# A change to a kernel

A Trainium2 kernel in raw Bass for eight cores. Each change is traced through the code before it is run; then its result is given, and at the end why.

## The reference

~~~python
import math
import jax, jax.numpy as jnp
from jax import lax
import numpy as np
D_MODEL = 1024
BATCH = 4
SEQ = 8192
DEPTH = 1
HEAD_DIM = 64
HEADS_PER_GROUP = 4
DILATED_PATTERNS = ((128, 1), (512, 4), (2048, 16))
N_GROUPS_A = 3
N_HEADS_A = N_GROUPS_A * HEADS_PER_GROUP
ATTN_WIDTH = N_HEADS_A * HEAD_DIM
ATTN_OUT_WIDTH = HEADS_PER_GROUP * HEAD_DIM
ALIBI_SPAN = 8.0
MASK_VALUE = -1e30
CONV_WIDTH = 768
CONV_K = 3
N_BRANCHES = 2
IN_COLS = 3 * ATTN_WIDTH + 3 * CONV_WIDTH + N_BRANCHES * D_MODEL
N_EXPERT_GROUPS = 4
EXPERTS_PER_GROUP = 8
N_EXPERTS = N_EXPERT_GROUPS * EXPERTS_PER_GROUP
TOP_K_WITHIN = 2
EXPERT_FF = 512
RMS_EPS = 1e-6
kernel_name = "hybrid_dilated_attn_shortconv_hmoe_encoder"
def rmsnorm(x, g):
    xf = x.astype(jnp.float32)
    y = xf * lax.rsqrt(jnp.mean(xf * xf, axis=-1, keepdims=True) + RMS_EPS) * g.astype(jnp.float32)
    return y.astype(x.dtype)
def alibi_slopes(n):
    return np.array([2.0 ** (-ALIBI_SPAN * (i + 1) / n) for i in range(n)], dtype=np.float32)
def dilated_window_attention(q, k, v, window, dilation, slopes):
    B, S, H, E = q.shape
    half = window // (2 * dilation)
    blk = half
    L = S // dilation
    nblk = -(-L // blk)
    Lp = nblk * blk
    def strided(a):
        return a.reshape(B, L, dilation, H, E).transpose(0, 2, 1, 3, 4)
    qs = jnp.pad(strided(q), ((0, 0), (0, 0), (0, Lp - L), (0, 0), (0, 0)))
    qs = qs.reshape(B, dilation, nblk, blk, H, E)
    def neighbours(a):
        ap = jnp.pad(strided(a), ((0, 0), (0, 0), (blk, Lp - L + blk), (0, 0), (0, 0)))
        return jnp.concatenate(
            [ap[:, :, s * blk:s * blk + Lp].reshape(B, dilation, nblk, blk, H, E) for s in range(3)],
            axis=3)
    ks = neighbours(k)
    vs = neighbours(v)
    scores = jnp.einsum('bdnqhe,bdnkhe->bdnhqk', qs, ks).astype(jnp.float32) * (E ** -0.5)
    qi = jnp.arange(blk)[:, None]
    kc = jnp.arange(3 * blk)[None, :]
    delta = kc - blk - qi
    key_pos = jnp.arange(nblk)[:, None, None] * blk - blk + kc[None]
    valid = (jnp.abs(delta) <= half)[None] & (key_pos >= 0) & (key_pos < L)
    dist = (jnp.abs(delta) * dilation).astype(jnp.float32)
    scores = scores - slopes.astype(jnp.float32)[:, None, None] * dist
    scores = jnp.where(valid[:, None], scores, MASK_VALUE)
    m = jnp.max(scores, axis=-1, keepdims=True)
    p = jnp.exp(scores - m)
    denom = jnp.sum(p, axis=-1, keepdims=True)
    out = jnp.einsum('bdnhqk,bdnkhe->bdnqhe', p, vs.astype(jnp.float32))
    out = out / jnp.moveaxis(denom, 3, 4)
    lse = jnp.moveaxis((m + jnp.log(denom))[..., 0], 3, 4)
    out = out.reshape(B, dilation, Lp, H, E)[:, :, :L].transpose(0, 2, 1, 3, 4).reshape(B, S, H, E)
    lse = lse.reshape(B, dilation, Lp, H)[:, :, :L].transpose(0, 2, 1, 3).reshape(B, S, H)
    return out, lse
def dilated_attention_mixer(q, k, v):
    B, S, _ = q.shape
    shp = (B, S, N_GROUPS_A, HEADS_PER_GROUP, HEAD_DIM)
    q, k, v = q.reshape(shp), k.reshape(shp), v.reshape(shp)
    slopes = jnp.asarray(alibi_slopes(N_HEADS_A).reshape(N_GROUPS_A, HEADS_PER_GROUP))
    outs, lses = [], []
    for g, (window, dilation) in enumerate(DILATED_PATTERNS):
        o, l = dilated_window_attention(q[:, :, g], k[:, :, g], v[:, :, g], window, dilation, slopes[g])
        outs.append(o)
        lses.append(l)
    outs = jnp.stack(outs, axis=0)
    w = jax.nn.softmax(jnp.stack(lses, axis=0), axis=0)
    merged = jnp.sum(w[..., None] * outs, axis=0)
    return merged.reshape(B, S, ATTN_OUT_WIDTH).astype(q.dtype)
def short_conv_mixer(b_gate, c_gate, x_in, conv_w):
    u = c_gate * x_in
    kern = conv_w.astype(u.dtype)[:, None, :]
    conv = lax.conv_general_dilated(u, kern, window_strides=(1,), padding=((CONV_K // 2, CONV_K // 2),),
                                    dimension_numbers=('NWC', 'WIO', 'NWC'), feature_group_count=CONV_WIDTH)
    return b_gate * conv
def hierarchical_moe(h, w_route_group, b_route_group, w_route_expert, b_route_expert, w1, w3, w2):
    B, S, D = h.shape
    t = h.reshape(B * S, D)
    coarse = (t @ w_route_group).astype(jnp.float32) + b_route_group.astype(jnp.float32)
    fine = (t @ w_route_expert).astype(jnp.float32) + b_route_expert.astype(jnp.float32)
    fine = fine.reshape(-1, N_EXPERT_GROUPS, EXPERTS_PER_GROUP)
    p_group = jax.nn.softmax(coarse, axis=-1)
    g_idx = lax.top_k(coarse, 1)[1][:, 0]
    pg = jnp.take_along_axis(p_group, g_idx[:, None], axis=1)[:, 0]
    fine_sel = jnp.take_along_axis(fine, g_idx[:, None, None], axis=1)[:, 0]
    p_exp = jax.nn.softmax(fine_sel, axis=-1)
    top_vals, top_idx = lax.top_k(p_exp, TOP_K_WITHIN)
    gate_w = pg[:, None] * top_vals / jnp.sum(top_vals, axis=-1, keepdims=True)
    expert_id = g_idx[:, None] * EXPERTS_PER_GROUP + top_idx
    combine = jnp.sum(jax.nn.one_hot(expert_id, N_EXPERTS, dtype=jnp.float32) * gate_w[..., None], axis=1)
    combine = combine.astype(t.dtype)
    out = jnp.zeros_like(t)
    for e in range(N_EXPERTS):
        hid = jax.nn.silu(t @ w1[e]) * (t @ w3[e])
        out = out + combine[:, e:e + 1] * (hid @ w2[e])
    return out.reshape(B, S, D)
def setup_inputs(seed: int = 0) -> dict:
    key = jax.random.key(seed)
    ks = jax.random.split(key, 20)
    f32 = jnp.float32
    D = D_MODEL
    def nrm(k, shape, fan_in):
        return jax.random.normal(k, shape, f32) * (fan_in ** -0.5)
    return {
        "x": jax.random.normal(ks[0], (BATCH, SEQ, D), f32),
        "norm_mix_g": 1.0 + 0.02 * jax.random.normal(ks[1], (DEPTH, D), f32),
        "w_in": nrm(ks[2], (DEPTH, D, IN_COLS), D),
        "b_gate": 0.01 * jax.random.normal(ks[3], (DEPTH, N_BRANCHES * D), f32),
        "conv_w": nrm(ks[4], (DEPTH, CONV_K, CONV_WIDTH), CONV_K),
        "w_attn_out": nrm(ks[5], (DEPTH, ATTN_OUT_WIDTH, D), ATTN_OUT_WIDTH),
        "w_conv_out": nrm(ks[6], (DEPTH, CONV_WIDTH, D), CONV_WIDTH),
        "w_out": nrm(ks[7], (DEPTH, D, D), D),
        "norm_ffn_g": 1.0 + 0.02 * jax.random.normal(ks[8], (DEPTH, D), f32),
        "w_route_group": nrm(ks[9], (DEPTH, D, N_EXPERT_GROUPS), D),
        "b_route_group": 0.01 * jax.random.normal(ks[10], (DEPTH, N_EXPERT_GROUPS), f32),
        "w_route_expert": nrm(ks[11], (DEPTH, D, N_EXPERTS), D),
        "b_route_expert": 0.01 * jax.random.normal(ks[12], (DEPTH, N_EXPERTS), f32),
        "w1": nrm(ks[13], (DEPTH, N_EXPERTS, D, EXPERT_FF), D),
        "w3": nrm(ks[14], (DEPTH, N_EXPERTS, D, EXPERT_FF), D),
        "w2": nrm(ks[15], (DEPTH, N_EXPERTS, EXPERT_FF, D), EXPERT_FF),
        "norm_final_g": 1.0 + 0.02 * jax.random.normal(ks[16], (D,), f32),
    }
def reference(x, norm_mix_g, w_in, b_gate, conv_w, w_attn_out, w_conv_out, w_out, norm_ffn_g,
              w_route_group, b_route_group, w_route_expert, b_route_expert, w1, w3, w2, norm_final_g):
    B, S, D = x.shape
    split_at = [ATTN_WIDTH, 2 * ATTN_WIDTH, 3 * ATTN_WIDTH,
                3 * ATTN_WIDTH + CONV_WIDTH, 3 * ATTN_WIDTH + 2 * CONV_WIDTH, 3 * ATTN_WIDTH + 3 * CONV_WIDTH]
    for l in range(DEPTH):
        h = rmsnorm(x, norm_mix_g[l])
        proj = h @ w_in[l]
        q, k, v, bg, cg, xin, gate_logits = jnp.split(proj, split_at, axis=-1)
        y_a = dilated_attention_mixer(q, k, v) @ w_attn_out[l]
        y_b = short_conv_mixer(bg, cg, xin, conv_w[l]) @ w_conv_out[l]
        gates = jax.nn.sigmoid(gate_logits + b_gate[l]).reshape(B, S, N_BRANCHES, D)
        merged = gates[:, :, 0] * y_a + gates[:, :, 1] * y_b
        x = x + merged @ w_out[l]
        h2 = rmsnorm(x, norm_ffn_g[l])
        x = x + hierarchical_moe(h2, w_route_group[l], b_route_group[l], w_route_expert[l],
                                 b_route_expert[l], w1[l], w3[l], w2[l])
    return rmsnorm(x, norm_final_g)
~~~

## The kernel

This version passes the check below. Parts that the changes do not touch are left out, as marked.

~~~python
import numpy as np
from contextlib import ExitStack
import concourse.bass as bass
import concourse.mybir as mybir
from concourse.bass_utils import run_bass_kernel_spmd
F32 = mybir.dt.float32
BF16 = mybir.dt.bfloat16
I32 = mybir.dt.int32
AF = mybir.ActivationFunctionType
ALU = mybir.AluOpType
AX = mybir.AxisListType
D = 1024
U = 2048
HALO = 1024
EXT = U + 2 * HALO
NT_EXT = EXT // 128
NT_OWN = U // 128
DIL = (1, 4, 16)
NVT = (17, 20, 32)
VT_OFF = (0, 17, 37)
NVT_ALL = 69
NE = 32
FF = 512
IN_COLS = 6656
N_CORES = 8
SEQ = 8192
MASKV = -30000.0
NTOK = 2 * U
# ... lines 29 to 37 stand in the diff
    return r * (NVT[g] // DIL[g]) + kt
ENG = {"pe": "PE", "sp": "SP"}
class Late:
    def __init__(self, fn):
# ... lines 42 to 48 left out
class Buf:
    __slots__ = ("name", "w", "r", "sem", "cnt", "bar")
    def __init__(self, name, bar=True):
        self.name = name
        self.bar = bar
        self.w = None
        self.r = {}
        self.sem = None
        self.cnt = 0
class Sched:
    CE = ("pe", "act", "dve", "pool")
    ALL = ("pe", "act", "dve", "pool", "sp")
    def __init__(self, nc, es):
# ... lines 62 to 64 left out
        self.esem = {e: es.enter_context(nc.semaphore("es_" + e)) for e in self.CE}
# ... lines 66 to 72 left out
    def _wait(self, eng, ev):
        if ev is None:
            return
        sem, val = ev
        if eng == "pe" and sem is self.esem["pe"]:
            return
        key = id(sem)
# ... lines 80 to 82 left out
        self.prog[eng].append(("w", None, sem, val))
# ... lines 84 to 90 left out
    def _commit(self, ev, reads, writes):
        sem, val = ev
        for b in reads:
            b.r[id(sem)] = ev
# ... lines 95 to 97 left out
    def op(self, eng, fns, reads=(), writes=()):
        self._deps(eng, reads, writes)
        if not isinstance(fns, (list, tuple)):
            fns = [fns]
        calls = [f(REC) for f in fns]
        for c in calls[:-1]:
            self.prog[eng].append(("i", c, None, 0))
        self.ecnt[eng] += 1
        sem = self.esem[eng]
        self.prog[eng].append(("i", calls[-1], sem, 1))
        ev = (sem, self.ecnt[eng])
        self._commit(ev, reads, writes)
        self.ninstr += len(fns)
        return ev
    def dma(self, q, fn, reads=(), writes=(), sembuf=None):
        self._deps(q, reads, writes)
        b = sembuf
        if b.sem is None:
            if b.name in self.semcache:
                old = self.semcache[b.name]
                b.sem, b.cnt = old.sem, old.cnt
                self.dma_bufs.remove(old)
            else:
                b.sem = self.es.enter_context(self.nc.semaphore("ds%d" % self.nsem))
                self.nsem += 1
            self.semcache[b.name] = b
            self.dma_bufs.append(b)
        b.cnt += 16
        self.prog[q].append(("i", fn(REC), b.sem, 16))
        ev = (b.sem, b.cnt)
        self._commit(ev, reads, writes)
        return ev
    def replay(self, eng, e):
        for kind, c, sem, inc in self.prog[eng]:
            if kind == "w":
                e.wait_ge(sem, inc)
            elif kind == "f":
                c(e)
            else:
# ... lines 137 to 149 left out
                if sem is not None:
                    ins.then_inc(sem, inc)
# ... lines 152 to 156 left out
    def run(self, eng, fn, reads=()):
        self._deps(eng, reads, ())
        self.prog[eng].append(("f", fn, None, 0))
    def barrier(self):
        for e in self.ALL:
            for x in self.CE:
                if self.ecnt[x] > 0:
                    self._wait(e, (self.esem[x], self.ecnt[x]))
        for b in self.dma_bufs:
            if b.bar:
                for e in self.ALL:
                    self._wait(e, (b.sem, b.cnt))
def build_nc(NU):
    nc = bass.Bass("TRN2", target_bir_lowering=False)
    es_outer = ExitStack()
    with es_outer as es:
        S = Sched(nc, es)
        def din(name, shape):
            return nc.dram_tensor(name, list(shape), F32, kind="ExternalInput").ap()
        x_d = din("x", [NU, EXT, D])
        kb_d = din("kbias", [128, NU * NVT_ALL])
# ... lines 178 to 180 left out
        g1_d = din("norm_mix_g", [128, 8])
        bg_d = din("b_gate", [128, 16])
        cw_d = din("conv_w", [128, 18])
# ... lines 184 to 186 left out
        g2_d = din("norm_ffn_g", [128, 8])
        wrg_d = din("w_route_group", [D, 4])
        brg_d = din("b_route_group", [4])
        wre_d = din("w_route_expert", [D, NE])
        bre_d = din("b_route_expert", [NE])
        wexp_d = din("w_experts", [NE, 128, WROW])
# ... lines 193 to 199 stand in the diff
        x1_d = nc.dram_tensor("x1_rows", [NTOK, D], F32).ap()
        y_d = nc.dram_tensor("y_rows", [NSLOT_T * 128, D], F32).ap()
        out_d = nc.dram_tensor("out", [NU * U, D], F32, kind="ExternalOutput").ap()
        def sb(name, shape, dt):
# ... lines 204 to 210 stand in the diff
        cwcol = sb("cwcol", [128, 6, 3], F32)
        br_bc = sb("br_bc", [128, 36], F32)
        kbias = sb("kbias_sb", [128, NU * NVT_ALL], F32)
        stat_a = sb("stat_a", [128, 64], F32)
        stat_b = sb("stat_b", [128, 64], F32)
        stat_c = sb("stat_c", [128, 64], F32)
        wr_bf = sb("wr_bf", [128, 8, 36], BF16)
        mhalf = sb("mhalf", [128, 1], F32)
        b_const = Buf("const")
        b_constp = Buf("constp")
# ... lines 221 to 225 left out
        def view(off, shape, dt):
            n = 1
            for s_ in shape[1:]:
                n *= s_
            esz = 2 if dt == BF16 else 4
            nb = n * esz
            assert off % 4 == 0 and nb % 4 == 0 and off + nb <= ARENA, (off, nb)
            ap = arena[:, off // 4:(off + nb) // 4]
            if dt != F32:
                ap = ap.bitcast(dt)
            if len(shape) == 3:
                ap = ap.rearrange("p (a b) -> p a b", a=shape[1])
            elif len(shape) == 4:
                ap = ap.rearrange("p (a b c) -> p a b c", a=shape[1], b=shape[2])
            return ap
        KB = 1024
        banks = [es.enter_context(nc.psum_tensor("bank%d" % i, [128, 512], F32)) for i in range(8)]
# ... lines 243 to 260 stand in the diff
            S.op("act", lambda e: e.activation(out=sq_ap, in_=src_ap, func=AF.Square, accum_out=ca),
                 reads=src_bufs, writes=[sq_buf, st])
        def norm_rstd(si):
            st = b_stat[si % 64]
            ca = stat_a[:, si % 64:si % 64 + 1]
            cb = stat_b[:, si % 64:si % 64 + 1]
# ... lines 267 to 273 stand in the diff
            cc = stat_c[:, si % 64:si % 64 + 1]
            S.op("act", lambda e: e.activation(out=xn_ap, in_=src_ap, func=AF.Identity, scale=cc),
                 reads=src_bufs + [st], writes=[xn_buf])
            pt = bank_bf(pbank)
            S.op("pe", [lambda e, c=c: e.transpose(out=pt[:, c, :], in_=xn_ap[:, c * 128:(c + 1) * 128], identity=ident_bf[:, :])
                        for c in range(8)], reads=[xn_buf, b_constp], writes=[pb[pbank]])
# ... lines 280 to 282 left out
        pc = [0]
        def precast(n):
            if pc[0] >= 3 * NE:
                return
            S._wait("pool", (S.esem["pe"], S.ecnt["pe"]))
            while n > 0 and pc[0] < 3 * NE:
                ex, j = divmod(pc[0], 3)
                pc[0] += 1
                n -= 1
                js = slice(j * 4096, (j + 1) * 4096)
                S.dma("pool", lambda e, ex=ex, js=js: e.dma_start(out=wb_d[ex][:, js], in_=wexp_d[ex][:, js]), sembuf=b_wb)
            b_wb.w = (b_wb.sem, b_wb.cnt)
# ... lines 295 to 301 stand in the diff
            xts = [view(64 * KB + i * 4 * KB, [128, D], F32) for i in range(NXS)]
            b_xt = [Buf("xt%d" % i) for i in range(NXS)]
            xns = [view(96 * KB + i * 2 * KB, [128, D], BF16) for i in range(2)]
            b_xn = [Buf("xn%d" % i) for i in range(2)]
            sq = view(100 * KB, [128, D], BF16)
            b_sq = Buf("sq")
            def p1_dma(t):
                S.dma("sp", lambda e: e.dma_start(out=xts[t % NXS], in_=x_d[u, t * 128:(t + 1) * 128, :]),
# ... lines 310 to 315 stand in the diff
            b_wqkv = [Buf("wqkv_%d" % j) for j in range(3)]
            ab_sb = view(A3 + 12 * KB, [128, 6, 512], F32)
            b_ab = Buf("abias")
            def load_qkv(g):
                for j in range(3):
                    S.dma("pool", lambda e, j=j, g=g: e.dma_start(out=wqkv[:, j, :, :].rearrange("p c n -> p (c n)"), in_=wqkv_d[g][j]),
                          writes=[b_wqkv[j]], sembuf=b_wqkv[j])
# ... lines 323 to 326 left out
            for t in range(NT_EXT):
# ... lines 328 to 334 left out
                if t == NT_EXT - NXS:
                    S.dma("sp", lambda e: e.dma_start(out=ab_sb, in_=abias_d.rearrange("p (a b) -> p a b", a=6)), writes=[b_ab], sembuf=b_ab)
            S.barrier()
            q_sb = view(A1, [128, 2, 2, U], BF16)
            k_sb = view(A1 + 16 * KB, [128, 2, EXT], BF16)
            v_sb = view(A1 + 32 * KB, [128, 32, 256], BF16)
            b_q, b_k, b_v = Buf("q"), Buf("k"), Buf("v")
            S.op("dve", [lambda e: e.memset(q_sb[64:128, :, 0, :], 0.0), lambda e: e.memset(q_sb[0:64, :, 1, :], 0.0)], writes=[b_q])
            acc_od = view(128 * KB, [128, 4, U], F32)
            b_acc_od = Buf("acc_od")
            NSL = 4
            pTs = [view(A3 + i * KB, [128, 512], BF16) for i in range(NSL)]
            Ssb = [view(A3 + 4 * KB + i * 2 * KB, [128, 512], F32) for i in range(NSL)]
            b_pT = [Buf("pT%d" % i) for i in range(NSL)]
# ... lines 349 to 351 left out
            def load_wcv(c):
                S.dma("pool", lambda e: e.dma_start(out=wcv[c % 2].rearrange("p j c n -> p (j c n)"), in_=wcv_d[c]),
                      writes=[b_wcv[c % 2]], sembuf=b_wcv[c % 2])
            pbi = 0
            evac_i = 0
# ... lines 357 to 364 stand in the diff
                    if evac_i % 2 == 0:
                        S.op("act", lambda e: e.copy(out=dst, in_=src), reads=reads, writes=writes)
                    else:
                        S.op("dve", lambda e: e.tensor_copy(out=dst, in_=src), reads=reads, writes=writes)
                for c in range(2):
                    for tb in range(4):
                        bk = pbi % 4
                        pbi += 1
                        t0 = HALO + tb * 512
                        S.op("pe", [lambda e, dc=dc, bk=bk, c=c, t0=t0: e.matmul(banks[bk][:, :], lhsT=wqkv[:, 0, dc, c * 128:(c + 1) * 128],
                                                                              rhs=hT[:, dc, t0:t0 + 512], start=(dc == 0), stop=(dc == 7))
                                    for dc in range(8)], reads=[bw[0], b_hT[t0 // 512]], writes=[pb[bk]])
                        S.op("act", lambda e: e.copy(out=q_sb[0:64, c, 0, tb * 512:(tb + 1) * 512], in_=banks[bk][0:64, :]), reads=[pb[bk]], writes=[b_q])
                        S.op("dve", lambda e: e.tensor_copy(out=q_sb[64:128, c, 1, tb * 512:(tb + 1) * 512], in_=banks[bk][64:128, :]), reads=[pb[bk]], writes=[b_q])
                precast(1)
# ... lines 380 to 398 stand in the diff
                    pair = vlist[i0:i0 + 2]
                    fns = []
                    for pi, (r, kt) in enumerate(pair):
                        s0 = HALO + r + dil * (128 * kt - 64)
                        for dc in range(8):
                            fns.append(lambda e, dc=dc, bk=bk, pi=pi, s0=s0: e.matmul(
# ... lines 405 to 416 left out
                def emit_S(i):
                    r, j, kk = steps[i]
                    kt = j + kk
                    bk = 2 + (i % NSL)
                    ks = HALO + r + dil * (128 * kt - 64) - kbase
                    qs = r + dil * 128 * j
                    fns = []
# ... lines 424 to 428 left out
                    sl = i % NSL
# ... lines 430 to 435 left out
                def emit_rest(i):
                    r, j, kk = steps[i]
                    kt = j + kk
                    sl = i % NSL
                    vl = vt_local(g, r, kt)
                    nb = 6 + ((i // 2) % 2)
                    fns = []
# ... lines 443 to 458 stand in the diff
                        src = banks[nb][:, :].rearrange("p (a b) -> p a b", a=4)
                        if g == 0:
                            S.op("dve", lambda e: e.tensor_copy(out=dst, in_=src), reads=[pb[nb]], writes=[b_acc_od])
                        else:
                            S.op("dve", lambda e: e.tensor_tensor(out=dst, in0=dst, in1=src, op=ALU.add), reads=[pb[nb]], writes=[b_acc_od])
                emit_S(0)
                emit_S(1)
                emit_S(2)
                for i in range(len(steps)):
# ... lines 468 to 474 stand in the diff
            ybT = view(A1, [128, 6, U], BF16)
# ... lines 476 to 493 stand in the diff
            c1_sb = [view(A1 + 24 * KB + i * 2 * KB, [128, 512], F32) for i in range(2)]
            u_sb = [view(A1 + 28 * KB + i * 9 * KB, [128, UW], F32) for i in range(2)]
            b_cg = [Buf("cg%d" % i) for i in range(2)]
# ... lines 497 to 510 stand in the diff
                      writes=[b_bun[sl][2]], sembuf=b_bun[sl][2])
                S.dma("pool", lambda e: e.dma_start(out=wg_b[sl].rearrange("p a c n -> p (a c n)"), in_=wgt_d[dcol]),
                      writes=[b_bun[sl][0]], sembuf=b_bun[sl][0])
            def conv_in(c, tb, it):
# ... lines 515 to 518 left out
                t0 = HALO + tb * 512
# ... lines 520 to 552 left out
            def load_xin(ot):
                S.dma("sp", lambda e: e.dma_start(out=acc[ot % 6], in_=x_d[u, HALO + ot * 128:HALO + (ot + 1) * 128, :]),
                      writes=[b_xin[ot % 6]], sembuf=b_xin[ot % 6])
            load_wcv(1)
            S.dma("pool", lambda e: e.dma_start(out=wout_sb.rearrange("p c n -> p (c n)"), in_=wout_d), writes=[b_wout], sembuf=b_wout)
            its = [(c, tb) for c in range(6) for tb in range(4)]
# ... lines 559 to 572 stand in the diff
            def mcol(tok):
                return tok if tok < 1024 else 3072 + (tok - 1024)
            b_mrg = [Buf("mrg%d" % i) for i in range(4)]
            gts = [view(A1 + 24 * KB + i * 2 * KB, [128, 512], F32) for i in range(4)]
            b_gt = [Buf("gt%d" % i) for i in range(4)]
# ... lines 578 to 589 stand in the diff
                    mc = mcol(tb * 512)
                    ps = 4 * (it4 % 2)
                    gs = 2 * (it4 % 2)
                    it4 += 1
                    bYA, bYB, bG0, bG1 = ps, ps + 1, ps + 2, ps + 3
                    S.op("pe", [lambda e, h=h: e.matmul(banks[bYA][:, :], lhsT=wao_b[sl][:, h, :], rhs=attn_T[:, h, blk],
# ... lines 596 to 617 left out
            S.barrier()
# ... lines 619 to 624 left out
            def p4_wout(ot):
                mc = mcol(ot * 128)
                for half in range(2):
                    bk = (ot % 2) * 2 + half
                    hs = slice(half * 512, (half + 1) * 512)
# ... lines 630 to 634 left out
            def p4_rest(ot):
# ... lines 636 to 638 left out
                S.dma("sp", lambda e: e.dma_start(out=xn_d[r0:r0 + 128, :], in_=xns4[i]), reads=[b_xn4[i]], sembuf=b_xn4[i])
                S.dma("sp", lambda e: e.dma_start(out=x1_d[r0:r0 + 128, :], in_=acc[ot % 6]), reads=[b_xin[ot % 6]], sembuf=b_xin[ot % 6])
            def p4_router(ot):
                bk = 6 + (ot % 2)
# ... lines 643 to 652 left out
            for ot in range(NT_OWN):
                if ot + 3 < NT_OWN:
                    p4_wout(ot + 3)
                if ot + 2 < NT_OWN:
                    norm_sq(acc[(ot + 2) % 6], [b_xin[(ot + 2) % 6]], sq4, b_sq4, ot + 2)
                    norm_rstd(ot + 2)
                p4_rest(ot)
                if ot >= 1:
# ... lines 661 to 670 stand in the diff
        tok_i = view(KEEP + 512, [128, NTK], I32)
        tab_i = view(KEEP + 1024, [128, 4], I32)
        b_slot, b_tok, b_tab, b_gate = Buf("slot"), Buf("tok"), Buf("tab"), Buf("gate")
        off = [0]
        def rv(shape, dt=F32):
            n = 1
            for s_ in shape[1:]:
                n *= s_
            nb = (n * (2 if dt == BF16 else 4) + 63) // 64 * 64
            v = view(off[0], shape, dt)
            off[0] += nb
            return v
        rc = rv([128, RC])
        b_rc = Buf("rc")
        S.dma("sp", lambda e: e.dma_start(out=rc, in_=rc_d[:, :]), writes=[b_rc], sembuf=b_rc)
# ... lines 686 to 695 left out
        def dv(fn, rd=(), wr=None):
            S.op("dve", fn, reads=[b_rc] + list(rd), writes=[b_r] if wr is None else [b_r] + list(wr))
# ... lines 698 to 737 left out
        tokp = rv([128, NTK])
        tokf = rv([128, NTK])
        ge = rv([128, NE])
# ... lines 741 to 747 stand in the diff
        LG = [b_log]
        def bc(ap, n):
            return ap.unsqueeze(2).to_broadcast([128, T, n])
        def first_hot(val, mx, n, cw, scr, dst):
# ... lines 752 to 805 left out
        dv(lambda e: e.tensor_scalar(out=ge, in0=ends, scalar1=pcol, scalar2=None, op0=ALU.is_le))
        dv(lambda e: e.tensor_scalar(out=gm1, in0=ends, scalar1=1.0, scalar2=pcol, op0=ALU.add, op1=ALU.is_le))
        dv(lambda e: e.tensor_reduce(out=ek[:, 0:1], in_=ge, axis=AX.X, op=ALU.add))
        dv(lambda e: e.tensor_reduce(out=ek[:, 1:2], in_=gm1, axis=AX.X, op=ALU.add))
        dv(lambda e: e.tensor_tensor(out=gm1, in0=ge, in1=nem, op=ALU.mult))
# ... lines 811 to 819 stand in the diff
            dv(lambda e, hf=hf: e.tensor_tensor(out=Sv[:, hf * 16:(hf + 1) * 16, :], in0=banks[hf][:, :].rearrange("p (t e) -> p t e", e=NE),
                                                in1=offs.unsqueeze(1).to_broadcast([128, 16, NE]), op=ALU.add), [pb[hf]])
        for kk, Ex in ((0, E1), (1, E2)):
            dv(lambda e, Ex=Ex: e.tensor_tensor(out=SE, in0=Sv, in1=Ex, op=ALU.mult))
            dv(lambda e, kk=kk: e.tensor_reduce(out=slot_f[:, kk, :], in_=SE, axis=AX.X, op=ALU.add))
# ... lines 825 to 831 left out
        for kk, (Bx, Ax) in ((0, (Boh, Aoh)), (1, (Boh2, Aoh2))):
# ... lines 833 to 855 left out
        S.barrier()
# ... lines 857 to 872 left out
        NYS = 4
# ... lines 874 to 877 left out
        def ring_load(j):
            def go(e):
                regs["ld"] = (S.reg(e, "ld_e", tab_i[j:j + 1, 0:1], NE - 1), S.reg(e, "ld_s", tab_i[j:j + 1, 2:3], (RING - 1) * WB, 1024),
                              S.reg(e, "ld_c", tab_i[j:j + 1, 3:4], 1) if j > 0 else None)
            S.run("sp", go, reads=[b_tab])
            S.dma("sp", lambda e: e.dma_start(out=Late(lambda: ring_at(regs["ld"][1], 0, WROW)),
                                              in_=Late(lambda: wb_d[bass.ds(regs["ld"][0], 1)].rearrange("a p n -> p (a n)")),
                                              cond=Late(lambda: regs["ld"][2])),
                  reads=[b_wb], writes=[b_ring[j % RING]], sembuf=b_ring[j % RING])
        def gather(j):
            S.dma("pool", lambda e: e.indirect_dma_start(out=xg[j % NXG], out_offset=None, in_=xn_d,
                                                         in_offset=bass.IndirectOffsetOnAxis(ap=tok_i[:, j:j + 1], axis=0)),
                  reads=[b_tok], writes=[b_xg[j % NXG]], sembuf=b_xg[j % NXG])
# ... lines 891 to 916 left out
        def m_down(j):
            for hf in range(2):
                bk = 4 + 2 * (j % 2) + hf
                S.op("pe", [lambda e, fc=fc, hf=hf, bk=bk: e.matmul(banks[bk][:, :], lhsT=hT2[j % 2][:, fc, :],
                                                                    rhs=Late(lambda: ring_at(regs["pe%d" % (j % 2)], 8192 + fc * 1024 + hf * 512, 512)),
                                                                    start=(fc == 0), stop=(fc == 3)) for fc in range(4)],
                     reads=[b_hT2[j % 2], b_ring[j % RING]], writes=[pb[bk]])
                dst = ys[j % NYS][:, hf * 512:(hf + 1) * 512]
                if hf == 0:
                    S.op("act", lambda e, bk=bk, dst=dst: e.copy(out=dst, in_=banks[bk][:, :]), reads=[pb[bk]], writes=[b_ys[j % NYS]])
                else:
# ... lines 928 to 936 stand in the diff
                gather(j + 3)
            if j < NJ:
                m_A(j)
            if j >= 1:
                m_hT(j - 1)
            if j < NJ:
                m_B(j)
            if j + 1 < NJ:
# ... lines 945 to 952 stand in the diff
        S.dma("sp", lambda e: e.dma_start(out=gF, in_=gf_d.partition_broadcast(128)), writes=[b_gF], sembuf=b_gF)
        NC_ = 6
        yas = [view(4 * KB + i * 4 * KB, [128, D], F32) for i in range(NC_)]
# ... lines 956 to 964 left out
        def c_load(t):
            i = t % NC_
            S.dma("sp", lambda e: e.dma_start(out=xrs[i], in_=x1_d[t * 128:(t + 1) * 128, :]), writes=[b_xr[i]], sembuf=b_xr[i])
            S.dma("pool", lambda e: e.indirect_dma_start(out=yas[i], out_offset=None, in_=y_d,
                                                         in_offset=bass.IndirectOffsetOnAxis(ap=slot_i[:, 0, t:t + 1], axis=0)),
                  reads=[b_slot], writes=[b_ya[i]], sembuf=b_ya[i])
            S.dma("pool", lambda e: e.indirect_dma_start(out=ybs[i], out_offset=None, in_=y_d,
                                                         in_offset=bass.IndirectOffsetOnAxis(ap=slot_i[:, 1, t:t + 1], axis=0)),
                  reads=[b_slot], writes=[b_yb2[i]], sembuf=b_yb2[i])
# ... lines 974 to 984 left out
        for t in range(T):
            if t + 1 < T:
                c_add(t + 1)
            sl = t % 4
            cc = stat_c[:, t:t + 1]
            S.op("dve", lambda e, t=t, sl=sl, cc=cc: e.scalar_tensor_tensor(out=ost[sl], in0=xrs[t % NC_], scalar=cc, in1=gF, op0=ALU.mult, op1=ALU.mult),
                 reads=[b_xr[t % NC_], b_stat[t], b_gF], writes=[b_ost[sl]])
            S.dma("sp", lambda e, t=t, sl=sl: e.dma_start(out=out_d[t * 128:(t + 1) * 128, :], in_=ost[sl]),
                  reads=[b_ost[sl]], sembuf=b_ost[sl])
            if t + NC_ - 1 < T:
                c_load(t + NC_ - 1)
        for b in S.dma_bufs:
            S._wait("sp", (b.sem, b.cnt))
# ... lines 998 to 1020 left out
        for kk in range(2):
# ... lines 1022 to 1027 left out
def key_bias(unit_start, seq_len):
    kb = np.zeros((128, NVT_ALL), dtype=np.float32)
    p = np.arange(128)
    for g in range(3):
        dil = DIL[g]
# ... lines 1033 to 1039 left out
def route_consts():
    rc = np.zeros((128, RC), dtype=np.float32)
    a = np.arange(128)
    rc[:, 0:128] = a[:, None] < a[None, :]
    rc[:, 128:256] = a[None, :]
    rc[:, 256:288] = 128.0 * np.arange(32)
# ... lines 1046 to 1051 stand in the diff
    units_per_seq = Sx // U
    xp = np.zeros((B, Sx + 2 * HALO, D), dtype=np.float32)
    xp[:, HALO:HALO + Sx] = x
    rows = lambda w, c: w.reshape(c, 128, -1).transpose(1, 0, 2)
    con = np.ascontiguousarray
    shared = {k: weights[k] for k in ("w_route_group", "b_route_group", "w_route_expert", "b_route_expert", "norm_final_g")}
# ... lines 1058 to 1067 left out
    we[:, :, 8192:] = weights["w2"].reshape(NE, 4, 128, D).transpose(0, 2, 1, 3).reshape(NE, 128, 4096)
    shared["w_experts"] = we
    shared["norm_mix_g"] = np.ascontiguousarray(weights["norm_mix_g"].reshape(8, 128).T)
    shared["norm_ffn_g"] = np.ascontiguousarray(weights["norm_ffn_g"].reshape(8, 128).T)
    shared["b_gate"] = np.ascontiguousarray(weights["b_gate"].reshape(16, 128).T)
# ... lines 1073 to 1081 stand in the diff
        xs = np.zeros((NU, EXT, D), dtype=np.float32)
        kb = np.zeros((128, NU * NVT_ALL), dtype=np.float32)
        for uu in range(NU):
# ... lines 1085 to 1102 left out
    return np.concatenate(outs, axis=0).reshape(B, Sx, D)
# ... lines 1104 to 1115 left out
~~~

## The check

Each version is built for the chip and then run in the instruction-level simulator with its race detector on. The run must end, and the outputs must be finite and agree with the reference within bounds. A version can fail by a data race, a semaphore race, a deadlock, NaN or inf, wrong values, a read of memory that it has not written, or a refusal by the build. The simulator fills memory that was never written with NaN and refuses most reads of bytes that still belong to an earlier tile.

## Change 1, to the kernel above

~~~diff
--- before.py
+++ after.py
@@ -29,9 +29,9 @@
 NTT = NTOK // 128
 NSLOT_T = 95
 NTK = 96
-RING = 4
+RING = 6
 WROW = 12288
-RC = 128 + 128 + 32 + 4 + 8 + 1
+RC = 128 + 128 + 32 + 4 + 8 + 1 + 5
 def sl_(start, step, n=128):
     return slice(start, start + (n - 1) * step + 1, step)
 def vt_local(g, r, kt):
@@ -193,7 +193,6 @@
         gf_d = din("norm_final_g", [D])
         ident_d = din("ident", [128, 128])
         abias_d = din("abias", [128, 3 * 2 * 4 * 128])
-        shift_d = din("shiftI", [128, 128])
         rc_d = din("rconst", [128, RC])
         wb_d = nc.dram_tensor("w_bf", [NE, 128, WROW], BF16).ap()
         xn_d = nc.dram_tensor("xn_rows", [NTOK, D], BF16).ap()
@@ -204,7 +203,6 @@
             return es.enter_context(nc.sbuf_tensor(name, list(shape), dt))
         ident_bf = sb("ident_bf", [128, 128], BF16)
         ones_bf = sb("ones_bf", [128, 64], BF16)
-        shiftI = sb("shiftI_sb", [128, 128], F32)
         g1col = sb("g1col", [128, 8], F32)
         g2col = sb("g2col", [128, 8], F32)
         bgate = sb("bgate", [128, 16], F32)
@@ -243,18 +241,23 @@
         pb = [Buf("bank%d" % i) for i in range(8)]
         def bank_bf(i):
             return banks[i][:, :].bitcast(BF16).rearrange("p (c n) -> p c n", c=8)
-        S.dma("pool", lambda e: e.dma_start(out=ident_bf[:, :], in_=ident_d[:, :]), writes=[b_constp], sembuf=b_constp)
-        S.dma("sp", lambda e: e.dma_start(out=shiftI[:, :], in_=shift_d[:, :]), writes=[b_const], sembuf=b_const)
-        S.dma("sp", lambda e: e.dma_start(out=g1col[:, :], in_=g1_d[:, :]), writes=[b_const], sembuf=b_const)
-        S.dma("sp", lambda e: e.dma_start(out=g2col[:, :], in_=g2_d[:, :]), writes=[b_const], sembuf=b_const)
-        S.dma("sp", lambda e: e.dma_start(out=bgate[:, :], in_=bg_d[:, :]), writes=[b_const], sembuf=b_const)
-        S.dma("sp", lambda e: e.dma_start(out=cwcol[:, :, :], in_=cw_d.rearrange("p (c k) -> p c k", k=3)), writes=[b_const], sembuf=b_const)
-        S.dma("sp", lambda e: e.dma_start(out=br_bc[:, 0:4], in_=brg_d.partition_broadcast(128)), writes=[b_const], sembuf=b_const)
-        S.dma("sp", lambda e: e.dma_start(out=br_bc[:, 4:36], in_=bre_d.partition_broadcast(128)), writes=[b_const], sembuf=b_const)
-        S.dma("sp", lambda e: e.dma_start(out=kbias[:, :], in_=kb_d[:, :]), writes=[b_const], sembuf=b_const)
-        S.dma("pool", lambda e: e.dma_start(out=wr_bf[:, :, 0:4], in_=wrg_d.rearrange("(c p) n -> p c n", p=128)), writes=[b_constp], sembuf=b_constp)
-        S.dma("pool", lambda e: e.dma_start(out=wr_bf[:, :, 4:36], in_=wre_d.rearrange("(c p) n -> p c n", p=128)), writes=[b_constp], sembuf=b_constp)
-        S.op("dve", [lambda e: e.memset(ones_bf[:, :], 1.0), lambda e: e.memset(mhalf[:, :], -0.5)], writes=[b_const])
+        b_ones = Buf("ones")
+        def load_consts():
+            for q, b, dst, src in (
+                    ("sp", b_const, g1col[:, :], g1_d[:, :]),
+                    ("sp", b_const, g2col[:, :], g2_d[:, :]),
+                    ("sp", b_const, bgate[:, :], bg_d[:, :]),
+                    ("sp", b_const, cwcol[:, :, :], cw_d.rearrange("p (c k) -> p c k", k=3)),
+                    ("sp", b_const, br_bc[:, 0:4], brg_d.partition_broadcast(128)),
+                    ("sp", b_const, br_bc[:, 4:36], bre_d.partition_broadcast(128)),
+                    ("sp", b_const, kbias[:, :], kb_d[:, :]),
+                    ("pool", b_constp, ident_bf[:, :], ident_d[:, :]),
+                    ("pool", b_constp, wr_bf[:, :, 0:4], wrg_d.rearrange("(c p) n -> p c n", p=128)),
+                    ("pool", b_constp, wr_bf[:, :, 4:36], wre_d.rearrange("(c p) n -> p c n", p=128))):
+                S.dma(q, lambda e, dst=dst, src=src: e.dma_start(out=dst, in_=src), sembuf=b)
+            for b in (b_const, b_constp):
+                b.w = (b.sem, b.cnt)
+        S.op("dve", [lambda e: e.memset(ones_bf[:, :], 1.0), lambda e: e.memset(mhalf[:, :], -0.5)], writes=[b_ones])
         def norm_sq(src_ap, src_bufs, sq_ap, sq_buf, si):
             st = b_stat[si % 64]
             ca = stat_a[:, si % 64:si % 64 + 1]
@@ -267,7 +270,7 @@
             cc = stat_c[:, si % 64:si % 64 + 1]
             S.op("pool", lambda e: e.tensor_scalar(out=cb, in0=ca, scalar1=1.0 / D, scalar2=1e-6, op0=ALU.mult, op1=ALU.add),
                  reads=[], writes=[st])
-            S.op("pool", lambda e: e.tensor_tensor(out=cc, in0=cb, in1=mhalf[:, 0:1], op=ALU.pow), reads=[b_const], writes=[st])
+            S.op("pool", lambda e: e.tensor_tensor(out=cc, in0=cb, in1=mhalf[:, 0:1], op=ALU.pow), reads=[b_ones], writes=[st])
             return cc, st
         def norm_fin(src_ap, src_bufs, gcol, dst_ap, dst_buf, xn_ap, xn_buf, si, pbank):
             st = b_stat[si % 64]
@@ -295,7 +298,8 @@
         logits = view(200 * KB, [128, NTT, 36], F32)
         b_log = Buf("logits")
         for u in range(NU):
-            S.barrier()
+            if u > 0:
+                S.barrier()
             hT = view(0, [128, 8, EXT], BF16)
             b_hT = [Buf("hT%d" % t) for t in range(8)]
             NXS = 8
@@ -310,6 +314,8 @@
                       writes=[b_xt[t % NXS]], sembuf=b_xt[t % NXS])
             for t in range(NXS - 1):
                 p1_dma(t)
+                if u == 0 and t == 3:
+                    load_consts()
             A1 = 64 * KB
             A3 = 160 * KB
             wqkv = view(A1 + 48 * KB, [128, 3, 8, 256], BF16)
@@ -357,8 +363,9 @@
             for g in range(3):
                 dil = DIL[g]
                 bw = b_wqkv
-                kblocks = list(range(8)) if g == 2 else list(range(1, 7))
-                kbase = kblocks[0] * 512
+                kbase = HALO - 64 * dil
+                klen = U + 128 * dil
+                kblocks = [(kbase + o, min(512, klen - o)) for o in range(0, klen, 512)]
                 def evac(dst, src, reads, writes):
                     nonlocal evac_i
                     evac_i += 1
@@ -380,19 +387,18 @@
                 for c in range(2):
                     if c == 1:
                         precast(1)
-                    for kbk in kblocks:
+                    for t0, kn in kblocks:
                         bk = pbi % 4
                         pbi += 1
-                        t0 = kbk * 512
-                        S.op("pe", [lambda e, dc=dc, bk=bk, c=c, t0=t0: e.matmul(banks[bk][:, :], lhsT=wqkv[:, 1, dc, c * 128:(c + 1) * 128],
-                                                                              rhs=hT[:, dc, t0:t0 + 512], start=(dc == 0), stop=(dc == 7))
-                                    for dc in range(8)], reads=[bw[1], b_hT[kbk]], writes=[pb[bk]])
-                        evac(k_sb[:, c, t0 - kbase:t0 - kbase + 512], banks[bk][:, :], [pb[bk]], [b_k])
+                        S.op("pe", [lambda e, dc=dc, bk=bk, c=c, t0=t0, kn=kn: e.matmul(banks[bk][:, 0:kn], lhsT=wqkv[:, 1, dc, c * 128:(c + 1) * 128],
+                                                                              rhs=hT[:, dc, t0:t0 + kn], start=(dc == 0), stop=(dc == 7))
+                                    for dc in range(8)], reads=[bw[1]] + b_hT[t0 // 512:(t0 + kn - 1) // 512 + 1], writes=[pb[bk]])
+                        evac(k_sb[:, c, t0 - kbase:t0 - kbase + kn], banks[bk][:, 0:kn], [pb[bk]], [b_k])
                 nkt = NVT[g] // dil
                 vlist = [(r, kt) for r in range(dil) for kt in range(nkt)]
                 precast(1)
                 for i0 in range(0, len(vlist), 2):
-                    if i0 == 8 + 4 * g:
+                    if i0 in (8, 16):
                         precast(1)
                     bk = pbi % 4
                     pbi += 1
@@ -443,16 +449,15 @@
                     for hp in range(2):
                         for h in (hp, 2 + hp):
                             fns.append(lambda e, h=h, hp=hp, nb=nb: e.matmul(
-                                banks[nb][64 * hp:64 * hp + 64, h * 128:(h + 1) * 128], lhsT=v_sb[:, vl, h * 64:(h + 1) * 64],
+                                banks[nb][64 * hp:64 * hp + 64, (h // 2) * 128:(h // 2 + 1) * 128], lhsT=v_sb[:, vl, h * 64:(h + 1) * 64],
                                 rhs=pTs[sl][:, h * 128:(h + 1) * 128], start=(kk == 0 and h == hp), stop=(kk == 1),
                                 skip_group_check=True, tile_position=(0, 64 * hp)))
                     for hp in range(2):
-                        op_ = 64 - 64 * hp
-                        fns.append(lambda e, hp=hp, op_=op_, nb=nb: e.matmul(
-                            banks[nb][op_:op_ + 64, :].rearrange("p (a b n) -> p a b n", a=2, b=2)[:, :, hp, :], lhsT=ones_bf[:, :],
+                        fns.append(lambda e, hp=hp, nb=nb: e.matmul(
+                            banks[nb][64 * hp:64 * hp + 64, 256:512].rearrange("p (a n) -> p a n", a=2), lhsT=ones_bf[:, :],
                             rhs=pTs[sl].rearrange("p (a b n) -> p a b n", a=2, b=2)[:, :, hp, :],
-                            start=False, stop=(kk == 1), skip_group_check=True, tile_position=(0, op_)))
-                    S.op("pe", fns, reads=[b_pT[sl], b_v, b_const], writes=[pb[nb]])
+                            start=False, stop=(kk == 1), skip_group_check=True, tile_position=(0, 64 * hp)))
+                    S.op("pe", fns, reads=[b_pT[sl], b_v, b_ones], writes=[pb[nb]])
                     if kk == 1:
                         qs = r + dil * 128 * j
                         dst = acc_od[:, :, sl_(qs, dil)]
@@ -468,7 +473,7 @@
                     if i + 3 < len(steps):
                         emit_S(i + 3)
                     emit_rest(i)
-                    if i % 10 == 9:
+                    if i % 7 == 5:
                         precast(1)
             S.barrier()
             attn_T = view(A3, [128, 2, U], BF16)
@@ -476,18 +481,11 @@
             b_attn, b_yb = Buf("attn_T"), Buf("ybT")
             def attn_norm(tb):
                 blk = slice(tb * 512, (tb + 1) * 512)
-                for hp in range(2):
-                    dn = acc_od[64 - 64 * hp:128 - 64 * hp, hp:hp + 3:2, blk]
-                    S.op("act", lambda e, dn=dn: e.activation(out=dn, in_=dn, func=AF.Ln), writes=[b_acc_od])
-                for hp in range(2):
-                    dn = acc_od[64 - 64 * hp:128 - 64 * hp, hp:hp + 3:2, blk]
-                    S.op("act", lambda e, dn=dn: e.activation(out=dn, in_=dn, func=AF.Exp, scale=-1.0), writes=[b_acc_od])
-                for h in range(4):
-                    hs = slice(64 * (h % 2), 64 * (h % 2) + 64)
-                    S.op("pe", lambda e, h=h: e.matmul(banks[7][:, :], lhsT=shiftI[:, :], rhs=acc_od[:, h, blk], start=True, stop=True),
-                         reads=[b_acc_od, b_const], writes=[pb[7]])
-                    S.op("dve", lambda e, h=h, hs=hs: e.tensor_tensor(out=attn_T[hs, h // 2, blk], in0=acc_od[hs, h, blk], in1=banks[7][hs, :], op=ALU.mult),
-                         reads=[pb[7], b_acc_od], writes=[b_attn])
+                dn = acc_od[:, 2:4, blk]
+                S.op("act", lambda e: e.activation(out=dn, in_=dn, func=AF.Ln), writes=[b_acc_od])
+                S.op("act", lambda e: e.activation(out=dn, in_=dn, func=AF.Exp, scale=-1.0), writes=[b_acc_od])
+                S.op("dve", lambda e: e.tensor_tensor(out=attn_T[:, :, blk], in0=acc_od[:, 0:2, blk], in1=dn, op=ALU.mult),
+                     reads=[b_acc_od], writes=[b_attn])
             UW = U + 2
             cg_sb = [view(A3 + 36 * KB + i * 2 * KB, [128, 512], F32) for i in range(2)]
             cge = view(A3 + 22 * KB, [128, 4], F32)
@@ -497,14 +495,15 @@
             b_cge = Buf("cge")
             b_u = [Buf("u%d" % i) for i in range(2)]
             b_c1 = [Buf("c1_%d" % i) for i in range(2)]
-            b_bun = [[Buf("bun%d_%d" % (i, j)) for j in range(3)] for i in range(2)]
-            wg_b = [view(A3 + 8 * KB + i * 7 * KB, [128, 2, 8, 128], BF16) for i in range(2)]
-            wao_b = [view(A3 + 12 * KB + i * 7 * KB, [128, 2, 128], BF16) for i in range(2)]
-            wco_b = [view(A3 + 12 * KB + 512 + i * 7 * KB, [128, 6, 128], BF16) for i in range(2)]
+            bo = [A3 + 8 * KB, A3 + 15 * KB, A3 + 24 * KB, A3 + 31 * KB]
+            b_bun = [[Buf("bun%d_%d" % (i, j)) for j in range(3)] for i in range(4)]
+            wg_b = [view(o, [128, 2, 8, 128], BF16) for o in bo]
+            wao_b = [view(o + 4 * KB, [128, 2, 128], BF16) for o in bo]
+            wco_b = [view(o + 4 * KB + 512, [128, 6, 128], BF16) for o in bo]
             wout_sb = view(A1 + 47 * KB, [128, 8, D], BF16)
             b_wout = Buf("wout")
             def load_bundle(dcol):
-                sl = dcol % 2
+                sl = dcol % 4
                 S.dma("pool", lambda e: e.dma_start(out=wao_b[sl].rearrange("p c n -> p (c n)"), in_=wao_d[dcol]),
                       writes=[b_bun[sl][1]], sembuf=b_bun[sl][1])
                 S.dma("pool", lambda e: e.dma_start(out=wco_b[sl].rearrange("p c n -> p (c n)"), in_=wco_d[dcol]),
@@ -559,14 +558,14 @@
             for it, (c, tb) in enumerate(its):
                 if tb == 1 and 1 <= c < 5:
                     load_wcv(c + 1)
-                if c == 5 and tb == 1:
-                    load_bundle(0)
+                if c == 5 and tb in (0, 2):
+                    load_bundle(tb // 2)
                 conv_in(c, tb, it)
                 if it > 0:
                     conv_out(*its[it - 1], it - 1)
                 if 4 <= it < 8:
                     attn_norm(it - 4)
-                if it % 2 == 1:
+                if it % 2 == 1 and it < 20:
                     precast(1)
             conv_out(*its[-1], len(its) - 1)
             S.barrier()
@@ -578,12 +577,13 @@
             for ot in range(5):
                 load_xin(ot)
             it4 = 0
+            load_bundle(2)
             for dcol in range(8):
-                sl = dcol % 2
-                if dcol + 1 < 8:
-                    load_bundle(dcol + 1)
+                sl = dcol % 4
+                if dcol + 3 < 8:
+                    load_bundle(dcol + 3)
                 for tb in range(4):
-                    if tb % 2 == 1:
+                    if tb == 1:
                         precast(1)
                     blk = slice(tb * 512, (tb + 1) * 512)
                     oblk = slice(HALO + tb * 512, HALO + (tb + 1) * 512)
@@ -661,10 +661,12 @@
                     p4_router(ot - 1)
                 if ot >= 1 and ot + 4 < NT_OWN:
                     load_xin(ot + 4)
+                if ot in (5, 10):
+                    precast(1)
             p4_router(NT_OWN - 1)
         T = NTT
         S.barrier()
-        KEEP = 140 * KB
+        KEEP = 198 * KB
         w1v = view(KEEP, [128, T], F32)
         w2v = view(KEEP + 128, [128, T], F32)
         slot_i = view(KEEP + 256, [128, 2, T], I32)
@@ -741,7 +743,8 @@
         gm1 = rv([128, NE])
         nem = rv([128, NE])
         ek = rv([128, 4])
-        ek_i = rv([128, 4], I32)
+        cmp6 = rv([128, 5])
+        q6 = rv([128, 1])
         assert off[0] <= KEEP, off[0]
         coarse = logits[:, :, 0:4]
         fine = logits[:, :, 4:36].rearrange("p t (g e) -> p t g e", g=4)
@@ -811,9 +814,9 @@
         dv(lambda e: e.tensor_reduce(out=ek[:, 2:3], in_=gm1, axis=AX.X, op=ALU.add))
         dv(lambda e: e.tensor_tensor(out=ek[:, 3:4], in0=ek[:, 0:1], in1=ek[:, 1:2], op=ALU.not_equal))
         dv(lambda e: e.tensor_scalar(out=ek[:, 0:1], in0=ek[:, 0:1], scalar1=float(NE - 1), scalar2=None, op0=ALU.min))
-        dv(lambda e: e.tensor_copy(out=ek_i, in_=ek))
-        dv(lambda e: e.tensor_single_scalar(out=ek_i[:, 2:3], in_=ek_i[:, 2:3], scalar=RING - 1, op=ALU.bitwise_and))
-        dv(lambda e: e.tensor_copy(out=ek[:, 2:3], in_=ek_i[:, 2:3]))
+        dv(lambda e: e.tensor_scalar(out=cmp6, in0=rc[:, 301:306], scalar1=ek[:, 2:3], scalar2=None, op0=ALU.is_le))
+        dv(lambda e: e.tensor_reduce(out=q6, in_=cmp6, axis=AX.X, op=ALU.add))
+        dv(lambda e: e.scalar_tensor_tensor(out=ek[:, 2:3], in0=q6, scalar=-float(RING), in1=ek[:, 2:3], op0=ALU.mult, op1=ALU.add))
         dv(lambda e: e.tensor_scalar(out=ek[:, 2:3], in0=ek[:, 2:3], scalar1=float(2 * WROW), scalar2=None, op0=ALU.mult))
         S.op("dve", lambda e: e.tensor_copy(out=tab_i, in_=ek), reads=[b_r], writes=[b_tab])
         for hf in range(2):
@@ -928,9 +931,10 @@
                     S.op("dve", lambda e, bk=bk, dst=dst: e.tensor_copy(out=dst, in_=banks[bk][:, :]), reads=[pb[bk]], writes=[b_ys[j % NYS]])
             S.dma("sp", lambda e: e.dma_start(out=y_d[j * 128:(j + 1) * 128, :], in_=ys[j % NYS]), reads=[b_ys[j % NYS]], sembuf=b_ys[j % NYS])
         NJ = NSLOT_T
-        for j in range(3):
+        for j in range(RING - 1):
             ring_load(j)
-            gather(j)
+            if j < 3:
+                gather(j)
         m_xT(0)
         for j in range(NJ + 1):
             if j + 3 < NJ:
@@ -945,8 +949,8 @@
                 m_xT(j + 1)
             if j >= 1:
                 m_down(j - 1)
-            if j + 3 < NJ:
-                ring_load(j + 3)
+            if j + RING - 1 < NJ:
+                ring_load(j + RING - 1)
         S.barrier()
         gF = view(0, [128, D], F32)
         b_gF = Buf("gF")
@@ -1046,6 +1050,7 @@
     rc[:, 288:292] = [4, 3, 2, 1]
     rc[:, 292:300] = [8, 7, 6, 5, 4, 3, 2, 1]
     rc[:, 300] = a
+    rc[:, 301:306] = RING * np.arange(1, 6)
     return rc
 def make_core_inputs(x, weights, n_cores, NU, seq_len):
     B, Sx, _ = x.shape
@@ -1073,9 +1078,6 @@
     shared["conv_w"] = np.ascontiguousarray(weights["conv_w"].reshape(3, 6, 128).transpose(2, 1, 0).reshape(128, 18))
     shared["ident"] = np.eye(128, dtype=np.float32)
     shared["abias"] = alibi_tables()
-    sh = np.zeros((128, 128), dtype=np.float32)
-    sh[(np.arange(128) + 64) % 128, np.arange(128)] = 1.0
-    shared["shiftI"] = sh
     shared["rconst"] = route_consts()
     maps = []
     for c in range(n_cores):
~~~

### Trace

1. The hunks in order.
- Constants: RING 4 to 6, RC 301 to 306. `shift_d`, `shiftI` and its DMA are deleted.
- Constants become `load_consts()`, issued after `p1_dma(3)` of unit 0. `ones_bf` and `mhalf` go under the new `b_ones`, and `norm_rstd` reads it. The barrier at u=0 goes.
- K projection: the window is trimmed to `kbase`, `klen` and `(t0, kn)` blocks.
- The precast places change in V, the S steps, conv, phase 3 and phase 4.
- PV and sum matmuls: numerators in bank columns 0:256, sums in 256:512 of the same partitions. `attn_norm` drops PE and bank 7.
- Bundles: four slots, loaded three ahead.
- Routing: KEEP moves from 140 to 198 KB, and modulo 6 is done by compares. The ring prefetch is five ahead.

2. Constants. Each DMA has no `writes`, only `sembuf=b`. After ten DMAs, `b_const.w = (sem, 112)` (7×16) and `b_constp.w = (sem, 48)`. Could a wait be met by a mixture of increments? No intermediate value is published as an event; every reader waits for the full total, which the Trainium skill's DMA page gives as the only value that means landed. The destinations are disjoint, `br_bc` 0:4 and 4:36 included. `.w` is set before any norm is issued, because the prefetch loop precedes the tile loop.

3. Removed barrier at u=0. What did it order? The constants and the `dve` memset. `mhalf` is read in `norm_rstd` with `reads=[b_ones]`, and `b_ones` has the DVE event. `ident_bf` is read by the transposes with `b_constp`. `ones_bf` is read in PV with `b_ones`. The gain column is read in `norm_fin` lines 280 to 282, which are left out, so whether `b_const` is in that list cannot be read here. `kbias` is used after the barrier that ends phase 1, and that barrier waits for each `dma_bufs` entry whose `bar` is set, the default. No arena bytes had an earlier user at u=0.

4. K window. g=0: kbase 960, klen 2176, blocks (960,512), (1472,512), (1984,512), (2496,512), (3008,128). g=1: kbase 768, klen 2560, five blocks. g=2: kbase 0, klen 4096, eight blocks. The reader uses `ks = HALO + r + dil*(128*kt-64) - kbase` = r + 128·dil·kt. Last key, g=0: 2048+127 = 2175, inside 2176. g=1: 3+2048+508 = 2559, inside 2560. g=2: 15+2048+2032 = 4095, inside 4096. Dependencies: block 960 takes `b_hT[1:3]`, and block 3008 takes `b_hT[5:7]` for tokens 3008 to 3135. Both are exact. The evacuation copies 0:kn only, so no unwritten PSUM is read.

5. PV layout. For i with kk=0: h=0 with start on partitions 0-63, columns 0:128; h=2 without start, columns 128:256; h=1 with start on 64-127; h=3 without; then sums in columns 256:512 of each half. Does a start clear something already accumulated? The PSUM page says a first matmul clears the bits of the whole bank on the quadrants it writes. The start of h=1 covers quadrants 2 and 3 only, and h=0 and h=2 are in 0 and 1. The sums come after both starts, find clear bits and overwrite at kk=0, then add at kk=1. `tile_position=(0, 64*hp)` equals the output's first partition. The rhs `(a b n)` with b=hp gives heads hp and 2+hp, so a = h//2, the same order as the numerators.

6. `acc_od[:, 0:2]` now has numerators with head 2a+hp at partitions 64·hp, and `2:4` has matching sums. `attn_T[hs, h//2]` used exactly that order before, so `acc_od[:, 0:2, blk]` times `dn` lands right. Ln then Exp in place: both write `b_acc_od`, and `_wait` skips only for PE, so ACT waits on itself. DVE reads `b_acc_od` and waits for Exp. Both SBUF inputs start at partition 0. For g=0 the copy fills all four slots before g=1 adds.

7. Bundles. Each is 4096+512+1536 = 6144 bytes: A3+8..14, 15..21, 24..30, 31..37 KB. `cge` is at A3+22 KB, `cg_sb` at A3+36..40 KB. Does slot 3 hit `cg_sb[0]`? Bytes 36..37 KB overlap. `load_bundle(3)` comes at dcol=0 and `load_bundle(2)` just before it; both follow the `S.barrier()` after the last `conv_out`. During conv only slots 0 and 1 are filled (tb 0 and 2 of c=5), at 8..14 and 15..21 KB. The bias table there was last used before the attention barrier. The views of `acc` and `wcv` are left out, so their offsets cannot be checked.
Reuse: at dcol=1, bundle 4 takes slot 0, last read by dcol=0, whose PE work is already issued. Bundle 7 is loaded at dcol=4. All eight are loaded, and nothing waits on later work.

8. Precast count: 96 chunks are needed. Before, visible: per group 1+1+1+1+3 = 7, so 21, plus conv 12, plus phase 3's 16 = 49, twice 98. Now per group: after q 1, in K 1, before V 1, V at i0 = 8 and 16 gives 2, steps 5, 12, 19, 26 give 4; that is 9, so 27. Conv: odd it below 20 is 10. Phase 3: 8. Phase 4: 2. The sum is 47, twice 94. Are two chunks of expert 31 left unwritten? The visible calls fall two short. Lines left out in phase 1, the V loop, phases 3 and 4 and routing may hold calls; a single one per unit makes 48×2 = 96 exactly. `precast` also takes a general n with a cap, which a flush would use. The printed lines do not settle it, and it stays the main doubt. If nothing fills the gap, the ring would load unwritten DRAM.

9. Precast in phase 4: the pool waits for PE work already issued (wout up to ot+3, router up to ot-1), none of which needs a later pool instruction. No cycle forms.

10. Modulo. `rc[:, 301:306]` = 6, 12, 18, 24, 30; RC 306 covers it. For ek=31: five compares true, 31-30 = 1. For 5: 0, giving 5. For 32: 2. `cmp6` and `q6` are written before being read, ordered by `b_r`. The scalar column is fp32 per partition. Largest offset 5·24576 = 122880, exact in fp32 and equal to the register bound.

11. Ring. Start: loads 0 to 4, gathers 0 to 2. At trip j=1, after `m_down(0)`, `ring_load(6)` uses `b_ring[0]`, whose last readers are tile 0's matmuls, so it waits for them. By distinct expert, load j+5 is at most six ahead of tile j-1, so the physical slot can only be that tile's or an older one, and PE runs matmuls in order. The last load is j=89, giving 94; `tab_i` has 128 rows. Gathers still go to j+3, as before.

12. KEEP. `tab_i` ends at 198 KB + 1040 bytes, below `logits` at 200 KB. The ring takes 6×24 = 144 KB; the placement in lines 857 to 872 is left out. The move off 140 KB is needed, since 144 KB from zero would cover it.

13. Weighing. Every printed change closes: masks, heads, modulo and slot reuse all agree. What is open sits in unseen lines: the 94 visible precast chunks, the gain-column read, and the ring views. The riskiest new access is the ring load into a sixth-back slot, closed by `writes=[b_ring[j % RING]]` against `m_down(j - 1)`. The forecast is a pass, with unwritten expert weights as the leading alternative.

Verdict before the run: it passes the check (chance of passing: 77 in 100).

### Result

The version produced NaN or inf.

~~~text
NonfiniteError: w_bf has 1048576 nan elements, 66.66666666666666%
~~~

## Trying a fix

Step 8 counted 94 chunks for 96. The message's 1048576 elements are two 128 × 4096 chunks of `w_bf`, and 66.67% is two of expert 31's three. One more `precast(1)` per unit is owed; `it < 22` adds it at `it` = 21, in an existing place.

~~~diff
--- before.py
+++ after.py
@@ -566,5 +566,5 @@
                 if 4 <= it < 8:
                     attn_norm(it - 4)
-                if it % 2 == 1 and it < 20:
+                if it % 2 == 1 and it < 22:
                     precast(1)
             conv_out(*its[-1], len(its) - 1)
~~~

The conv loop now gives 11 chunks, so a unit gives 48 and two units 96: every part of expert 31 is written, and `b_wb.w` carries the full total to `ring_load`. The new chunk waits only for PE work issued before it, so no cycle forms, and it takes no space. Expert 31 comes last in the ring, so routing and most ring loads have likely run. The combine and the final values remain untested. Chance of passing: 90 in 100.

The patched version passed the check.

The pass confirms that one more chunk per unit was what `w_bf` lacked, and that the combine and final values hold in the check; the patched version was not run on a chip. The patch cures the fault and gives up only the absence of a conv `precast` at `it` = 21. A third call in phase 4, at `if ot in (5, 10):`, would also make 96 by count. The forecast's "most ring loads have likely run" was a guess about order.

## Why change 1 failed

The deciding rule comes from the code: `precast(1)` copies one chunk per call, `w_bf` is filled by nothing else printed, and all 3 × 32 chunks need a call. `divmod(93, 3)` is (31, 0), so the last chunk copied holds columns 0 to 4095 of expert 31. The count rests on the left-out lines holding no further call. The message bears that out, since exactly two chunks of one expert held the simulator's NaN fill for unwritten memory.

Before the change the visible calls exceeded the need, and `if pc[0] >= 3 * NE: return` stopped the surplus. The reader is likely the `ring_load` of expert 31; the message names no instruction.

A chip would be harmed, by the code: `ring_load` would fetch whatever DRAM held as weights for tokens routed to expert 31. Not run.

The trace in hindsight. Step 8 had the right recount, 94 of 96, but did not let it decide. It supposed that "a single one per unit makes 48×2 = 96 exactly", or a flush, might stand in left-out lines. Step 13 then stated "Every printed change closes". That sentence is false, because the count had not closed. Its next sentence, that what is open "sits in unseen lines", is false for the count too: the shortfall stood in the printed call sites.

The printed code gave more than the step used. By the step's own figures the earlier call sites made 98, enough without any hidden call. Per unit the change cut 2 calls from the conv site and 8 of phase 3's sixteen, ten in all, and added eight: six in the groups and two in phase 4. The new placement in phase 4 looked like a top-up for the total, and it was one call per unit short.

The trace named no second fault, only this one as its main doubt, and the passing run showed none.

To carry over. When a change moves the call sites of a routine that does one piece of a fixed job per call, sum the calls over all loops and compare with the pieces needed. A printed total that falls short, where the old one sufficed, means missing pieces unless an unprinted call supplies them, and should weigh heavily in the forecast.
